# A change to a kernel

A Trainium2 kernel in raw Bass. Each change is traced through the code before it is run; then its result is given, and at the end why.

## The inputs

From the reference program:

~~~python
D_MODEL = 1024
BATCH = 1
SEQ = 1024
DEPTH = 2
CHUNK = 64
N_A = DEPTH // 2
N_B = DEPTH - N_A
HEAD_DIM = 64
H_A = D_MODEL // HEAD_DIM
D_ATT = H_A * HEAD_DIM
Q_BLOCK = 128
H_B = D_MODEL // HEAD_DIM
KV_B = 4
GROUP_B = H_B // KV_B
WINDOW = 128
N_WIN_CHUNKS = WINDOW // CHUNK
D_FF = 2816
CONV_W = 3
EPS = 1e-6
NEG = -1e30
kernel_name = "yoco_fox_swa_sink_convffn_adaln"
_drawn_inputs = setup_inputs
def setup_inputs(seed: int = 0) -> dict:
    key = jax.random.key(seed)
    ks = jax.random.split(key, 24)
    D = D_MODEL
    nrm = jax.random.normal
    f32 = jnp.float32
    return {
        "x": nrm(ks[0], (BATCH, SEQ, D), f32),
        "c": nrm(ks[1], (BATCH, D), f32),
        "ada_w": nrm(ks[2], (DEPTH, D, 6 * D), f32) * (0.5 * D ** -0.5),
        "ada_b": nrm(ks[3], (DEPTH, 6 * D), f32) * 0.02,
        "norm1_g": 1.0 + 0.02 * nrm(ks[4], (DEPTH, D), f32),
        "norm2_g": 1.0 + 0.02 * nrm(ks[5], (DEPTH, D), f32),
        "a_w_in": nrm(ks[6], (N_A, D, 3 * D_ATT + H_A), f32) * D ** -0.5,
        "a_b_f": 2.0 + 0.5 * nrm(ks[7], (N_A, H_A), f32),
        "a_w_o": nrm(ks[8], (N_A, D_ATT, D), f32) * D_ATT ** -0.5,
        "kv_ada_w": nrm(ks[9], (D, 2 * D), f32) * (0.5 * D ** -0.5),
        "kv_ada_b": nrm(ks[10], (2 * D,), f32) * 0.02,
        "kv_norm_g": 1.0 + 0.02 * nrm(ks[11], (D,), f32),
        "kv_w": nrm(ks[12], (D, 2 * KV_B * HEAD_DIM), f32) * D ** -0.5,
        "b_w_q": nrm(ks[13], (N_B, D, H_B * HEAD_DIM), f32) * D ** -0.5,
        "b_sinks": nrm(ks[14], (N_B, H_B), f32),
        "b_w_o": nrm(ks[15], (N_B, H_B * HEAD_DIM, D), f32) * (H_B * HEAD_DIM) ** -0.5,
        "ffn_w_up": nrm(ks[16], (DEPTH, D, 2 * D_FF), f32) * D ** -0.5,
        "ffn_conv_w": nrm(ks[17], (DEPTH, CONV_W, 2 * D_FF), f32) * CONV_W ** -0.5,
        "ffn_conv_b": nrm(ks[18], (DEPTH, 2 * D_FF), f32) * 0.02,
        "ffn_w_down": nrm(ks[19], (DEPTH, D_FF, D), f32) * D_FF ** -0.5,
        "final_g": 1.0 + 0.02 * nrm(ks[20], (D,), f32),
    }
def setup_inputs(seed=0):
    import zlib
    import numpy as np
    out = dict(_drawn_inputs(seed))
    spreads = {}
    factors = {'norm1_g': 8.0,
     'norm2_g': 6.618,
     'kv_ada_b': 8.0,
     'kv_norm_g': 8.0,
     'b_sinks': 4.38,
     'ffn_conv_b': 7.198,
     'final_g': 2.937}
    for name, (base, spread) in spreads.items():
        noise = np.random.default_rng([zlib.crc32(name.encode()), seed]).standard_normal(out[name].shape)
        drawn = base * np.exp(spread * noise) if base else spread * noise
        out[name] = __import__('jax').numpy.asarray(drawn.astype(out[name].dtype))
    for name, factor in factors.items():
        out[name] = (out[name] * factor).astype(out[name].dtype)
    return out
~~~

## The kernel

This version passes the check below. Parts that the changes do not touch are left out, as marked.

~~~python
from contextlib import ExitStack
import numpy as np
import concourse.bass as bass
from concourse import mybir
F32 = mybir.dt.float32
F32R = mybir.dt.float32r
ALU = mybir.AluOpType
ACT = mybir.ActivationFunctionType
P = 128
D = 1024
S = 1024
HALF = 512
KT = D // P
HD = 64
NH = D // HD
KV = 4
CH = 64
FF = 2816
FT = FF // P
NG = 4
EPS = 1e-6
NEG = -1e30
QSCALE = 1.0 / 8.0
W_ATT_A = 0
W_OUT_A = W_ATT_A + 6 * NG
W_FFN = [W_OUT_A + 8, 0]
W_KV = W_FFN[0] + 3 * FT
W_Q_B = W_KV + 4
W_OUT_B = W_Q_B + 8
W_FFN[1] = W_OUT_B + 8
W_TILES = W_FFN[1] + 3 * FT
RAW = 2
SPL = 3
M_SH1, M_SC1, M_G1, M_SH2, M_SC2, M_G2 = (8 * i for i in range(6))
M_L1 = 48
M_KV = 96
G_N1, G_N2, G_KV, G_FIN = 0, 16, 32, 40
TASKS = [(0, kb) for kb in range(4)] + [(1, kb) for kb in range(8)]
NT = len(TASKS)
LAG = 3
NP = 4
MAXIMA = [(i, 0) for i in range(8)] + [(i, 1) for i in range(4, 8)]
NM = len(MAXIMA)
MAX_V = [0, 0, 0, 3, 3, 3, 3, 0]
MAX_K = (1, 4, 7)
MAX_T = [[2, 1, 1, 1, 1, 1, 1, 2, 2, 0, 0, 0], [0, 0, 2, 1, 2, 1, 2, 1, 2, 1, 0, 0]]
MAX_T.append(MAX_T[0])
V_EARLY = 3
V_TASK = 4 * NT - V_EARLY
PREFACE = 16
FILL_1 = [2] * 16
FILL_1_FIRST = [2] * 8
FILL_2 = [0] * (2 * NT) + [1, 1, 1, 1, 1, 2] * 2 + [3, 2, 2, 2] * 2
PAIR_LOADS = {27: (0, 1, 2), 28: (3, 4), 30: (5,), 33: (6,)}
PAIR_SPLITS = {33: (0,), 34: (1,)}
PAIRS_BEHIND = list(range(2, 8))
OUT_BEHIND = list(range(7))
PAIRS = FT
NORMAL = 2
PRODUCTS = [("A11", "B11", 3), ("A12", "B21", 0), ("S1", "T1", 1), ("S2", "T2", 3), ("S4", "B22", 1),
            ("A22", "T4", 2), ("S3", "T3", 3)]
T_AT = {"T1": 0, "T3": 1, "T2": 2, "T4": 3}
BLOCKS = 4 * NORMAL + 9 * (PAIRS - NORMAL) + 4
ADA_PAIRS = list(range(3, 19))
def pair_block(p):
    return 4 * p if p < NORMAL else 4 * NORMAL + 9 * (p - NORMAL)
def pair_tile(p):
    return 2 * p if p < NORMAL else 2 * NORMAL + 3 * (p - NORMAL)
def last_block_of(t):
    if t < 2 * NORMAL:
        return [2, 3, 5, 7][t]
    if t >= 3 * FT - 2:
        return BLOCKS - 4 + 2 * (t - 3 * FT + 2) + 1
    return pair_block(NORMAL + (t - 2 * NORMAL) // 3) + [4, 5, 8][(t - 2 * NORMAL) % 3]
def half_block(it, half):
    p = 2 * it + 2 + half
    return pair_block(p) + 7 if p < PAIRS else BLOCKS - 4 + 2 * half
def up_count(layer, p, i):
    per_layer = 2 * NORMAL + 7 * (PAIRS - NORMAL)
    return per_layer * layer + (2 * p if p < NORMAL else 2 * NORMAL + 7 * (p - NORMAL)) + i + 1
def strassen_count(layer, p):
    return (PAIRS - NORMAL) * layer + p - NORMAL
def maxima_at(counts, at):
    a = sum(counts[:at])
    return range(a, a + counts[at])
def task_span(t):
    c, kb = TASKS[t]
    lo = max(kb * P, c * HALF)
    return lo, (c + 1) * HALF - lo
def qk_part(n):
    return (n % 2, n // 2) if n < 4 else (n % 4 // 2, n % 2)
def qk_pos(n):
    pair = n // 4
    if pair == 0:
        return 2 + n % 2
    return 6 * (pair // 2) + 4 * (pair % 2) + n % 4 // 2
def qk_steps(g, T):
    if T < 2 * NT:
        fill, done, first = (FILL_1, 0, 8 * g + 4) if g else (FILL_1_FIRST, PREFACE, 4)
    elif g < NG - 1:
        fill, done, first = FILL_2, 0, 8 * g + 8
    else:
        return []
    if T >= len(fill):
        return []
    a = done + sum(fill[:T])
    return [(first + i // KT, i % KT) for i in range(a, a + fill[T])]
def qk_done(g, T):
    return [n for n, k in (qk_steps(g, T - 1) if T else []) if k == KT - 1]
def program(nc, x_t, c_row, ada_t, mod_b, gains, w_stream, w_f, b_f, sinks, conv, ident, mask,
            stair, alibi, out_t):
    ctx = ExitStack()
    with ctx:
        base = (nc.sbuf_base + 63) // 64 * 64
        K_ = 1024
        def at(name, shape, dt, kb):
            return nc.alloc_sbuf_tensor_at(name, shape, dt, offset=base + int(kb * K_))
        def sem(name):
            return ctx.enter_context(nc.semaphore(name))
        H = at("H", [P, KT, 2, S], F32R, 0)
        Hf = at("Hf", [P, KT, 2, S], F32, 0)
        ada_raw0 = at("ada_raw0", [P, KT, 2, D], F32, 0)
        cb0 = at("cb0", [P, D], F32, 160)
        X = at("X", [P, KT, S], F32, 64)
        w_raw = at("w_raw", [P, RAW, 1024], F32, 96)
        w_spl = at("w_spl", [P, SPL, 2, 1024], F32R, 104)
        QS = [at(f"QS{i}", [P, 2, S], F32R, kb) for i, kb in enumerate((64, 80))]
        QM = [at(f"QM{i}", [P, 2, S], F32R, kb) for i, kb in enumerate((72, 88))]
        KS = [at(f"KS{i}", [P, 2, S], F32R, kb) for i, kb in enumerate((128, 144))]
        KL = [at(f"KL{i}", [P, 2, S], F32R, kb) for i, kb in enumerate((136, 152))]
        V = at("V", [P, KT, 2, 6, HD], F32R, 160)
        negF = at("negF", [P, 2, S], F32, 184)
        PH = [at(f"PH{i}", [P, HALF], F32R, 192 + 2 * i) for i in range(NP)]
        PF = [at(f"PF{i}", [P, HALF], F32, 200 + 2 * i) for i in range(NP)]
        PL = [at(f"PL{i}", [P, HALF], F32R, 200 + 2 * i) for i in range(NP)]
        O_st = at("O_st", [P, S], F32, 208)
        rec = at("rec", [P, HALF], F32, 212)
        ada_raw_o = at("ada_raw_o", [P, 2, 4, D], F32, 160)
        cbO = at("cbO", [P, D], F32, 204)
        O_rawA = at("O_rawA", [P, 4, S], F32, 128)
        wvg = at("wvg", [P, KT, 2, 272], F32R, 128)
        zb = at("zb", [P, 8, 16], F32, 205.5)
        za = at("za", [P, 8, 16], F32, 206)
        ze = at("ze", [P, 8, 16], F32, 206.5)
        zl = at("zl", [P, 8, 16], F32, 207)
        lf = at("lf", [P, 8, 16], F32, 207.5)
        wf_raw = at("wf_raw", [P, KT, 16], F32, 204)
        tri = at("tri", [P, P], F32, 204.5)
        mask_f = at("mask_f", [P, P], F32, 205)
        nF16 = at("nF16", [16, S], F32, 200)
        sq = at("sq", [P, 2, S], F32, 145)
        ss = at("ss", [P, S], F32, 156)
        rstd = at("rstd", [P, S], F32, 180)
        tn = at("tn", [P, 2, S], F32, 184)
        hf = at("hf", [P, 2, S], F32, 192)
        TB = at("TB", [P, 4, 2, 4, HALF], F32R, 128)
        TBf = at("TBf", [P, 4, 2, 4, HALF], F32, 128)
        tnF = at("tnF", [P, 2, S], F32, 192)
        rstdF = at("rstdF", [P, S], F32, 200)
        T13 = at("T13", [P, 2, HALF], F32, 204)
        T24 = at("T24", [P, 2, HALF], F32, 210)
        cV = at("cV", [P, 2, S], F32, 192)
        cG = at("cG", [P, S], F32, 200)
        sU = at("sU", [P, HALF], F32, 204)
        s5 = at("s5", [P, HALF], F32, 206)
        S3f = at("S3f", [P, HALF], F32, 208)
        ada_raw_f = at("ada_raw_f", [P, 2, HALF], F32, 210)
        cbF = at("cbF", [P, HALF], F32, 214)
        PAD = CH
        KSB = at("KSB", [P, KV, PAD + S], F32R, 128)
        KLB = at("KLB", [P, KV, PAD + S], F32R, 145)
        VB = at("VB", [P, 8, KV, 2, HD], F32R, 162)
        VBs = at("VBs", [P, 8, KV, 2, HD], F32R, 64)
        QB = at("QB", [P, 2, S // CH, 2, CH], F32R, 80)
        PB = [at(f"PB{i}", [P, 4, P], F32, kb) for i, kb in enumerate((178, 180, 196))]
        PTB = [at(f"PTB{i}", [P, 2, 512], F32R, kb) for i, kb in enumerate((182, 200))]
        bias_s = at("bias_s", [P, 8, P], F32, 186)
        O_stB = [at(f"O_stB{i}", [P, S], F32, kb) for i, kb in enumerate((190, 204))]
        O_tmpB = at("O_tmpB", [P, 4, CH], F32, 194)
        CB = 215.5
        mask_r = at("mask_r", [P, P], F32R, CB + 0.0)
        id_r = at("id_r", [P, P], F32R, CB + 0.5)
# ... lines 183 to 204 left out
        BK = [ctx.enter_context(nc.psum_tensor(f"bank{i}", [P, 4, HALF], F32)) for i in range(2)]
        def bank(i, lo=0, hi=HALF):
            return BK[i // 4][:, i % 4, lo:hi]
        def pair(i):
            return BK[i // 4][:, i % 4:i % 4 + 2, :].rearrange("p a b -> p (a b)")
        PV_BANK, PJ_BANK = 6, 7
        dO = nc.dram_tensor("scratch_o", [8, P, S], F32).ap()
        dX = nc.dram_tensor("scratch_x", [KT, P, S], F32).ap()
        dF = nc.dram_tensor("scratch_f", [16, S], F32).ap()
        dC = nc.dram_tensor("scratch_c", [1, D], F32).ap()
# ... lines 215 to 318 left out
        NORM_IN = [None, (wo_ev, 0), (dn_ev, 80), (wo_ev, 8), (dn_ev, 88 + 80)]
        MODS = [(G_N1, M_SC1, M_SH1), (G_N2, M_SC2, M_SH2), (G_KV, M_KV + 8, M_KV),
                (G_N1 + 8, M_L1 + M_SC1, M_L1 + M_SH1), (G_N2 + 8, M_L1 + M_SC2, M_L1 + M_SH2)]
        def tile_order(pos):
            return pos - 3 * FT * sum(pos >= w0 + 3 * FT for w0 in W_FFN)
        def block_at(layer, b, part, lo=0, hi=HALF):
            u = (W_FFN[layer] + b // 2) % SPL
            return w_spl[:, u, part, b % 2 * HALF + lo:b % 2 * HALF + hi]
        def raw_at(layer, tile, half):
            return w_raw[:, (W_FFN[layer] + tile) % RAW, half * HALF:half * HALF + HALF]
        def raw_value(layer, tile):
            return 16 * ((W_FFN[layer] + tile) // RAW + 1)
        def weight_source(layer, p, name):
            t = pair_tile(p)
            if name == "S3":
                return S3f[:]
            return raw_at(layer, t + (name in ("S1", "A22")), int(name in ("A12", "S4", "A22")))
        def hid_at(it, s, part):
            if it == FT // 2 - 1:
                return TB[:, 2, part, 2 * s:2 * s + 2, :]
            return H[:, 2 * s:2 * s + 2, part, HALF:S]
        def hf_at(k):
            return TBf[:, k % 4, 0, 2 * (k // 4):2 * (k // 4) + 2, :].rearrange("p a b -> p (a b)")
        def q_bank(hp, hh):
            return 6 + hh if hp else hh
# ... lines 344 to 346 left out
            def load(pos, u, free):
                if free is not None:
                    sp.wait_ge(w_ready, free)
                sp.dma_start(w_raw[:, u % RAW, :], w_stream[pos]).then_inc(raw_in[u % RAW], 16)
# ... lines 351 to 413 left out
            def tile(pos):
                for layer, w0 in enumerate(W_FFN):
                    if 0 <= pos - (w0 + 3 * FT) < SPL:
                        pool.wait_ge(b_used, BLOCKS * (layer + 1) - 6 + 2 * (pos - (w0 + 3 * FT)) + 2)
                        split(pos, pos, 16 * (pos // RAW + 1), None)
                        return
                split(pos, pos, 16 * (pos // RAW + 1), tile_order(pos) - SPL + 1)
            def ffn(layer):
                w0, n0 = W_FFN[layer], BLOCKS * layer
                def low(b, src):
                    pool.wait_ge(b_hi, n0 + b + 1)
                    for q in (0, 256):
                        last = pool.tensor_tensor(block_at(layer, b, 1, q, q + 256), src[:, q:q + 256],
                                                  block_at(layer, b, 0, q, q + 256).bitcast(F32), ALU.subtract)
                    last.then_inc(b_ready, 1)
                def blocks(dst, x, y, op):
                    for q in (0, 256):
                        last = pool.tensor_tensor(dst[:, q:q + 256], x[:, q:q + 256], y[:, q:q + 256], op)
                    last.then_inc(s_sum, 1)
                def raw(t):
                    pool.wait_ge(raw_in[(w0 + t) % RAW], raw_value(layer, t))
# ... lines 435 to 478 left out
        def _(pe):
# ... lines 480 to 488 left out
            def h_cols(lo, n):
                return lambda k, part: H[:, k, part, lo:lo + n]
            def w_tile(u):
                return lambda k, part: w_spl[:, u % SPL, part, k * P:k * P + P]
            def over_partitions(src, first, last_one, release=0, released=w_used):
                for hh in range(2):
                    last = pe.matmul(bank(hh), ones[:], src[:, hh * HALF:hh * HALF + HALF], start=first, stop=last_one)
                    if hh == 0 and release:
                        last.then_inc(released, release)
                last.then_inc(sum_ps, 1)
            def square_sum(n, release=0, released=w_used):
                pe.wait_ge(ss_done, 7 * n)
                over_partitions(ss, True, False, release, released)
                pe.wait_ge(sq_done, 8 * n + 8)
                over_partitions(sq[:, 1], False, True)
# ... lines 504 to 550 left out
            def v_step(g, tt, between=True):
# ... lines 552 to 555 left out
                else:
                    pe.wait_ge(v_lo, 8 * g + tt - 1)
                maxima = list(maxima_at(MAX_V, tt)) if between else []
                for k in range(KT):
                    last = product(bank(6 + tt % 2, 0, 256), lambda k, a: H[:, k, a, tt * P:tt * P + P],
# ... lines 561 to 593 left out
            def turn_max(h):
                pe.wait_ge(nm_done, 3 * h + 3)
                pe.transpose(bank(0, 0, P)[0:16], nmx[h % 2][:], id_f[:]).then_inc(mt_ps, 1)
# ... lines 597 to 651 left out
            for g in range(NG):
# ... lines 653 to 656 left out
                for T in range(4 * NT):
                    hl, t = T // NT, T % NT
                    score(g, T)
                    if T >= LAG:
                        value(g, T - LAG)
                    maxima = list(maxima_at(MAX_T[hl], t)) if hl < 3 else []
                    steps = qk_steps(g, T)
                    while maxima or steps:
# ... lines 665 to 674 left out
            def out_step(layer, m, k, release=0):
                for hh in range(2):
                    last = product(bank(4 + 2 * ((m + layer) % 2) + hh), w_tile([W_OUT_A, W_OUT_B][layer] + m),
                                   h_cols(hh * HALF, HALF), [k], release=release * (hh == 0))
                if k == KT - 1:
                    last.then_inc(wo_ps, 1)
            def out_tile(layer, m):
                pe.wait_ge(w_ready, tile_order([W_OUT_A, W_OUT_B][layer] + m) + 1)
                if m >= 2:
                    pe.wait_ge(wo_ev, 8 * layer + m - 1)
                for k in range(KT):
                    if m == 0:
                        pe.wait_ge(o_lo, 8 * layer + k + 1)
                    out_step(layer, m, k, int(k == 0 and m > 0))
            def out_first(ks):
                for k in ks:
                    if k == 0:
                        pe.wait_ge(w_ready, tile_order(W_OUT_B) + 1)
                        pe.wait_ge(qB_lo, 16)
                    pe.wait_ge(o_lo, 8 + k + 1)
                    out_step(1, 0, k, int(k == 0))
            def out_two():
                out_first(OUT_BEHIND)
                pe.wait_ge(w_ready, tile_order(W_OUT_B + 1) + 1)
                pe.wait_ge(o_addB, 64)
                for k in range(KT - 1):
                    out_step(1, 1, k)
                out_first([KT - 1])
                out_step(1, 1, KT - 1, 1)
            def ffn(layer):
                w0, n0 = W_FFN[layer], BLOCKS * layer
                used = [0]
                def first_of(mm):
                    if used[0]:
                        mm.then_inc(b_used, used[0])
                    used[0] = 0
# ... lines 711 to 753 left out
                        if name == "S4":
                            pe.wait_ge(u_copy, 4 * n + 2)
                        if name == "S3":
                            pe.wait_ge(u_copy, 4 * n + 3)
                        for k in range(4):
                            if right in T_AT:
                                mov = lambda y: TB[:, k, y, T_AT[right], :]
                            else:
                                k0, h0 = 4 * (right[1] == "2"), HALF * (right[2] == "2")
                                mov = lambda y: H[:, k0 + k, y, h0:h0 + HALF]
                            last = three(bank(b), pair_block(p) + i, k, mov, k == 0 and name in ("A11", "A12", "S1", "A22"),
                                         k == 3, k == 0)
                        last.then_inc(up_ps, 1)
                        used[0] = 1
                def down(it, half):
                    b = half_block(it, half)
                    pe.wait_ge(b_ready, n0 + b + 2)
                    for m in range(4 * half, 4 * half + 4):
                        if it == 0 and m == 0:
                            pe.wait_ge(cv2, 2 * FT * layer + 4)
                        elif it or m >= 2:
                            pe.wait_ge(dn_ev, 88 * layer + 8 * it + m - 1)
                        for hh in range(2):
                            for s in range(2):
                                if m + hh == 0:
                                    pe.wait_ge(hid_lo, FT * layer + 2 * it + s + 1)
                                last = three(bank(4 + 2 * (m % 2) + hh), b + s, m % 4,
                                             lambda y: hid_at(it, s, y)[:, hh, :], s == 0, s == 1, m % 4 + hh + s == 0)
                        last.then_inc(dn_ps, 1)
                    used[0] = 2
                first_pair()
                second_pair()
                for p in range(NORMAL, PAIRS):
                    it, half = (p - NORMAL) // 2, p % 2
                    seven(p)
                    down(it, half)
                down(FT // 2 - 1, 0)
                down(FT // 2 - 1, 1)
                return used[0]
            for m in range(8):
                out_tile(0, m)
            square_sum(1, 1)
            square_sum(2, ffn(0), b_used)
            pe.wait_ge(w_ready, tile_order(W_KV + 1) + 1)
            for k in range(KT):
                pe.wait_ge(h_lo, 16 + k + 1)
                for n in range(4):
                    last = product(bank(n), w_tile(W_KV + n // 2), h_cols((n % 2) * HALF, HALF), [k])
                    if k == KT - 1:
                        last.then_inc(kb_ps, 1)
            for k in range(KT):
                if k % 4 == 0:
                    pe.wait_ge(w_ready, tile_order(W_KV + 2 + k // 4) + 1)
                for tt in range(8):
                    for a, b in ((0, 0), (0, 1), (1, 0)):
                        last = pe.matmul(bank(4 + tt // 2, tt % 2 * 256, tt % 2 * 256 + 256),
                                         H[:, k, a, tt * P:tt * P + P],
                                         w_spl[:, (W_KV + 2 + k // 4) % SPL, b, (k % 4) * 256:(k % 4) * 256 + 256],
                                         start=(k == 0 and a + b == 0 and tt % 2 == 0),
                                         stop=(k == KT - 1 and a == 1), skip_group_check=True)
                        if k % 4 == 0 and tt + a + b == 0:
                            last.then_inc(w_used, 1 if k else 2)
                last.then_inc(vk_ps, 1)
            def q_quarter(hp, qd):
                if qd == 0:
                    pe.wait_ge(w_ready, tile_order(W_Q_B + hp) + 1)
                if qd % 2 == 0 and 2 * hp + qd // 2 >= 2:
                    pe.wait_ge(qB_lo, 2 * hp + qd // 2 - 1)
                for k in range(4 * (qd % 2), 4 * (qd % 2) + 4):
                    if hp == 0 and qd < 2:
                        pe.wait_ge(h_lo, 24 + k + 1)
                    last = product(bank(q_bank(hp, qd // 2)), w_tile(W_Q_B + hp), h_cols(qd // 2 * HALF, HALF), [k],
                                   release=int(qd == 0 and k == 0))
                if qd % 2:
                    last.then_inc(qB_ps, 1)
            def scores_b(u):
                hp, qd = u // 4, u % 4
                if qd == 0:
                    pe.wait_ge(qB_lo, 2 * hp + 2)
                if u >= 2:
                    pe.wait_ge(sB_read, u - 1)
                for j in range(4):
                    n = 4 * qd + j
                    q = QB[:, hp % 2, n, :, :].rearrange("p e q -> p (e q)")
                    pe.matmul(bank(u % 2, j * P, j * P + P), q, KSB[:, hp // 2, n * CH:n * CH + P],
                              start=True, stop=False)
                    last = pe.matmul(bank(u % 2, j * P, j * P + P), q, KLB[:, hp // 2, n * CH:n * CH + P],
                                     start=False, stop=True)
                last.then_inc(sB_ps, 1)
            def turn_b(u):
                pe.wait_ge(pB, u + 1)
                if u >= 2:
                    pe.wait_ge(ptB_lo, u - 1)
                for j in range(4):
                    last = pe.transpose(bank(2 + u % 2, j * P, j * P + P), PB[u % 3][:, j, :], id_f[:])
                last.then_inc(tB_ps, 1)
            def values_b(u):
                hp, qd = u // 4, u % 4
                g = hp // 2
                pe.wait_ge(ptB_lo, u + 1)
                if u >= 2:
                    pe.wait_ge(o_addB, 2 * (u - 1))
                for j in range(4):
                    n = 4 * qd + j
                    v = (VB if n % 2 else VBs)[:, n // 2, g, :, :].rearrange("p a b -> p (a b)")
                    for part in range(2):
                        last = pe.matmul(bank(4 + u % 2, j * P, j * P + P), v, PTB[u % 2][:, part, j * P:j * P + P],
                                         start=(part == 0), stop=(part == 1))
                last.then_inc(pvB_ps, 1)
            pe.wait_ge(kb_lo, 2)
            for qd in range(4):
                q_quarter(0, qd)
            pe.wait_ge(kb_lo, 8)
            q_quarter(1, 0)
            for u in range(35):
                if u < 32:
                    scores_b(u)
                if u == 3:
                    pe.wait_ge(vs_in, 48)
                if 2 <= u <= 33:
                    turn_b(u - 2)
                if u >= 3:
                    values_b(u - 3)
                if u < 27:
                    q_quarter((u + 1) // 4 + 1, (u + 1) % 4)
            out_two()
            for m in range(2, 8):
                out_tile(1, m)
            square_sum(3, 1)
            ffn(1)
            square_sum(4)
        @block.scalar
        def _(act):
            def squares(n):
                def one(k):
                    if n == 0:
                        act.wait_ge(x_in[k // 2], 16)
                    else:
                        s_, v_ = NORM_IN[n]
                        act.wait_ge(s_, v_ + k + 1)
                    if k >= 2:
                        act.wait_ge(ss_done if n else sum_ps, 7 * (n - 1) + k - 1 if n else k - 1)
                    nc.scalar.activation(sq[:, k % 2], X[:, k], ACT.Square).then_inc(sq_done, 1)
                return one
            def root(n):
                dst = rstdF if n in (1, 3) else rstd
                nc.scalar.preload_act_table_set("natural_log_exp_and_others")
                act.wait_ge(sum_ps, 8 + 2 * n)
                nc.scalar.activation(dst[:], pair(0), ACT.Ln, bias=eps_s[:], scale=1.0 / D).then_inc(rt_done, 1)
                act.wait_ge(rt_done, n + 1)
                nc.scalar.activation(dst[:], dst[:], ACT.Exp, scale=-0.5).then_inc(rs_done, 1)
            def modulate(hn, used=None):
                sh = MODS[hn][2]
                for k in range(KT):
                    act.wait_ge(t_done, 8 * hn + k + 1)
                    if k >= 2 and hn not in (1, 4):
                        act.wait_ge(h_lo, 8 * hn + k - 1)
                    a, b = coef[:, 8 * hn + k:8 * hn + k + 1], mods[:, sh + k:sh + k + 1]
                    dst, src = (hf_at(k), tnF[:, k % 2]) if hn in (1, 4) else (hf[:, k % 2], tn[:, k % 2])
                    nc.scalar.activation(dst, src, ACT.Identity, scale=a, bias=b)
                    if used is not None:
                        act.wait_ge(used, k + 1)
                    nc.scalar.activation(H[:, k, 0], src, ACT.Identity, scale=a, bias=b).then_inc(h_hi, 1)
            act.dma_start(cb0[:], c_row[0:1, :].partition_broadcast(P)[:, 0, :]).then_inc(c_in, 16)
            for dst, src in ((modb, mod_b), (gain, gains), (id_f, ident), (bf_s, b_f), (sink_s, sinks), (conv_s, conv)):
                act.dma_start(dst[:], src).then_inc(const_in, 16)
            for dst, src in ((wf_raw, w_f), (tri, stair[:, 0:P]), (mask_f, mask)):
                act.dma_start(dst[:], src).then_inc(gate_in, 16)
            act.wait_ge(c_in, 16)
            nc.scalar.activation(cb0[:], cb0[:], ACT.Silu).then_inc(cact_done, 1)
            act.wait_ge(cact_done, 1)
            act.dma_start(dC, cb0[0:1, :]).then_inc(c_out, 16)
            act.wait_ge(set_done, 1)
            act.wait_ge(const_in, 16 * 6)
            nc.scalar.activation(id_r[:], id_f[:], ACT.Copy).then_inc(id_done, 1)
            for k in range(8):
                squares(0)(k)
            root(0)
            act.wait_ge(gate_in, 48)
            nc.scalar.activation(mask_r[:], mask_f[:], ACT.Copy)
            nc.scalar.activation(wvg[:, :, 0, 256:272], wf_raw[:], ACT.Copy).then_inc(const_r, 1)
            modulate(0)
            def load_negf(h):
                act.dma_start(negF[:, h % 2, :], dF[h:h + 1, :].partition_broadcast(P)[:, 0, :]
                              ).then_inc(nf_in[h % 2], 16)
            def load_ada(m):
                if m < 8:
                    if m >= 2:
                        act.wait_ge(ada_step, ADA_1 + 4 * (m - 1))
                    act.dma_start(ada_raw_o[:, m % 2], ada_t.rearrange("b p k -> p b k")[:, M_G1 + m:M_G2 + m + 1:8]
                                  ).then_inc(adao_in[m % 2], 16)
            def qk_high(n, e):
                pp, (is_k, hh) = n // 4 % 2, qk_part(n)
                act.wait_ge(qk_ps, n + 1)
                rows = bank(4 + n if n < 4 else 6 + n % 2)[64 * e:64 * e + 64]
                cols = slice(hh * HALF, hh * HALF + HALF)
                if is_k:
                    nc.scalar.activation(KS[pp][64:128, e, cols], rows, ACT.Copy)
                    nc.scalar.activation(KS[pp][0:64, e, cols], rows, ACT.Copy).then_inc(qk_hi, 1)
                else:
                    nc.scalar.activation(QM[pp][0:64, e, cols], rows, ACT.Copy, scale=QSCALE)
                    nc.scalar.activation(QS[pp][0:64, e, cols], rows, ACT.Copy, scale=QSCALE).then_inc(qk_hi, 1)
            def v_high(g, j):
                b, tt = (6 + j % 2, j) if g else ((4 + j) % 8, (4 + j) % 8)
                act.wait_ge(v_ps, 8 * g + (j if g else tt) + 1)
                if g:
                    act.wait_ge(pv_ps, 4 * NT * g - 7 + j)
                nc.scalar.activation(V[:, tt, :, 0:3:2, :], bank(b, 0, 256).rearrange("p (a e d) -> p a e d", a=2, e=2),
                                     ACT.Copy).then_inc(v_hi, 1)
            def exp_task(g, T):
                h, n_task = 4 * g + T // NT, 4 * NT * g + T
                c, kb = TASKS[T % NT]
                n = task_span(T % NT)[1]
                act.wait_ge(s_ps, n_task + 1)
                if n_task >= NP:
                    act.wait_ge(pv_ps, n_task - NP + 1)
                nc.scalar.activation(PF[n_task % NP][:, 0:n], bank(4 + n_task % 2, 0, n), ACT.Exp,
                                     bias=negFT[:, kb, h:h + 1]).then_inc(p_exp, 1)
            def high_task(g, T):
                n_task = 4 * NT * g + T
                n = task_span(T % NT)[1]
                act.wait_ge(p_exp, n_task + 1)
                nc.scalar.activation(PH[n_task % NP][:, 0:n], PF[n_task % NP][:, 0:n], ACT.Copy).then_inc(p_hi, 1)
            def log_sums(chunk):
                h, c = chunk // 2, chunk % 2
                act.wait_ge(pv_ps, NT * h + 4 + 8 * c)
                if chunk >= 2:
                    act.wait_ge(o_add, chunk - 1)
                e = h % 2
                nc.scalar.activation(rec[64 * c:64 * c + 64, :], bank(2 + chunk % 2)[64 - 64 * e:128 - 64 * e],
                                     ACT.Ln).then_inc(o_ln, 1)
            def inverse_sums(chunk):
                c = chunk % 2
                act.wait_ge(o_ln, chunk + 1)
                nc.scalar.activation(rec[64 * c:64 * c + 64, :], rec[64 * c:64 * c + 64, :], ACT.Exp,
                                     scale=-1.0).then_inc(o_rec, 1)
            def send_head(h):
                act.wait_ge(o_add, 2 * (h + 1))
                e = h % 2
                act.dma_start(dO[h // 2, 64 * e:64 * e + 64, :], O_st[64 * e:64 * e + 64, :]).then_inc(o_out[e], 16)
            def behind(g, T):
                for chunk in range(8 * g, 8 * g + 7):
                    step = T - NT * (chunk // 2 - 4 * g) - 3 - 8 * (chunk % 2)
                    if step == LAG + 1:
                        log_sums(chunk)
                    if step == LAG + 2:
                        inverse_sums(chunk)
                    if step == LAG + 5 and chunk % 2 and chunk < 2 * 14:
                        send_head(chunk // 2)
            def load_o(k):
                for e in range(2):
                    act.wait_ge(o_out[e], 16 * (k + 1))
                act.dma_start(O_rawA[:, k % 4], dO[k]).then_inc(o_in[k % 4], 16)
            def o_high(k):
                act.wait_ge(o_in[k % 4], 16 * (k // 4 + 1))
                nc.scalar.activation(H[:, k, 0], O_rawA[:, k % 4], ACT.Copy).then_inc(o_hi, 1)
# ... lines 1010 to 1084 left out
                def t_high(kk, which):
                    act.wait_ge(tt_f, 12 * layer + 3 * kk + (1 if which == 0 else 3))
                    nc.scalar.activation(TB[:, kk, 0, 2 * which:2 * which + 2, :], (T13, T24)[which][:],
                                         ACT.Copy).then_inc(tt_hi, 1)
# ... lines 1089 to 1106 left out
                def next_high(p, i):
                    if p + 1 < PAIRS:
                        block_high(p + 1, i)
                    elif i < 4:
                        block_high(p, 9 + i)
                def u_copy_of(p, i, dst, b, sums):
                    act.wait_ge(up_ps, up_count(layer, p, i))
                    if sums:
                        act.wait_ge(c_sum, sums)
                    nc.scalar.activation(dst[:], bank(b), ACT.Copy).then_inc(u_copy, 1)
# ... lines 1117 to 1124 left out
                def silu(p):
                    act.wait_ge(cv2, 2 * (FT * layer + p) + 1)
                    nc.scalar.activation(cG[:], cG[:], ACT.Silu).then_inc(silu_done, 1)
# ... lines 1128 to 1165 left out
                    def load(i):
                        if ADA_PAIRS[0] <= p <= ADA_PAIRS[-1] + 1:
                            load_ada(8 * (p - ADA_PAIRS[0]) + i + 2)
                    if p == ADA_PAIRS[0]:
                        load_ada(0)
                        load_ada(1)
                    block_high(p, 4)
                    block_high(p, 5)
                    if p > ADA_PAIRS[0]:
                        load(-2)
                        load(-1)
                    if p == NORMAL:
                        act.wait_ge(tt_lo, 8 * layer + 8)
                    u_copy_of(p, 0, sU, 3, n)
                    block_high(p, 6)
                    load(0)
                    if p % 2 == 0:
                        high((p - 2) // 2, 0)
                        high((p - 2) // 2, 1)
                    block_high(p, 7)
                    u_copy_of(p, 2, s5, 1, None)
                    block_high(p, 8)
                    load(1)
                    load(2)
                    u_copy_of(p, 3, sU, 3, n + 1)
                    next_high(p, 0)
                    next_high(p, 1)
                    act.wait_ge(c_sum, n + 2)
                    tap(p, 0, pair(0))
                    load(3)
                    next_high(p, 2)
                    u_copy_of(p, 6, sU, 3, n + 2)
                    load(4)
                    if p == PAIRS - 1:
                        high(FT // 2 - 1, 0)
                    else:
                        next_high(p, 3)
                    act.wait_ge(c_sum, n + 4)
                    tap(p, 1, pair(2))
                    silu(p)
                    load(5)
                block_high(PAIRS - 1, 12)
                high(FT // 2 - 1, 1)
            squares(1)(7)
            root(1)
            modulate(1)
            ffn(0)
            for k in range(8):
                squares(2)(k)
            act.dma_start(dX.rearrange("k p s -> p k s"), X[:]).then_inc(x_out, 16)
            root(2)
            modulate(2)
            for n in range(4):
                act.wait_ge(kb_ps, n + 1)
                for e in range(2):
                    rows = bank(n)[64 * e:64 * e + 64]
                    gk = 2 * (n // 2) + e
                    cols = slice(PAD + n % 2 * HALF, PAD + n % 2 * HALF + HALF)
                    nc.scalar.activation(KSB[64:128, gk, cols], rows, ACT.Copy)
                    last = nc.scalar.activation(KSB[0:64, gk, cols], rows, ACT.Copy)
                last.then_inc(kb_hi, 1)
            modulate(3, vk_ps)
            act.wait_ge(vk_ps, 8)
            for b in range(4):
                nc.scalar.activation(VB[:, 2 * b:2 * b + 2, :, 0, :],
                                     bank(4 + b).rearrange("p (t h d) -> p t h d", t=2, h=4),
                                     ACT.Copy).then_inc(kb_hi, 1)
            act.wait_ge(x_out, 16)
            act.wait_ge(h_lo, 32)
            act.wait_ge(kb_lo, 8)
            act.dma_start(VBs[64:128].bitcast(F32), VB[0:64].bitcast(F32)).then_inc(vs_in, 16)
            act.dma_start(VBs[0:64, 1:8].bitcast(F32), VB[64:128, 0:7].bitcast(F32)).then_inc(vs_in, 16)
            act.dma_start(bias_s[:], alibi).then_inc(vs_in, 16)
            def q_high(hp, hh):
                act.wait_ge(qB_ps, 2 * hp + hh + 1)
                for e in range(2):
                    rows = bank(q_bank(hp, hh))[64 * e:64 * e + 64].rearrange("p (n q) -> p n q", q=CH)
                    last = nc.scalar.activation(QB[0:64, hp % 2, 8 * hh:8 * hh + 8, e, :], rows, ACT.Copy,
                                                scale=QSCALE)
                last.then_inc(qB_hi, 1)
            q_high(0, 0)
            q_high(0, 1)
            def send_pair(hp):
                act.wait_ge(o_addB, 8 * hp + 8)
                for e in range(2):
                    act.dma_start(dO[hp, 64 * e:64 * e + 64, :], O_stB[hp % 2][64 * e:64 * e + 64]
                                  ).then_inc(o_outB[hp % 2][e], 16)
            def load_pair(k):
                if k == 0:
                    act.wait_ge(qB_ps, 16)
                for e in range(2):
                    act.wait_ge(o_outB[k % 2][e], 16 * (k // 2 + 1))
                act.dma_start(Hf[:, k, 1], dO[k]).then_inc(ob_in[k], 16)
            def pair_high(k):
                act.wait_ge(ob_in[k], 16)
                nc.scalar.activation(H[:, k, 0], Hf[:, k, 1], ACT.Copy).then_inc(o_hi, 1)
            for u in range(35):
                if 2 <= u <= 33:
                    v = u - 2
                    act.wait_ge(tB_ps, v + 1)
                    if v >= 2:
                        act.wait_ge(pvB_ps, v - 1)
                    nc.scalar.activation(PTB[v % 2][:, 0], bank(2 + v % 2), ACT.Copy).then_inc(ptB_hi, 1)
                if u >= 7 and u % 4 == 3:
                    send_pair(u // 4 - 1)
                if u >= 3:
                    v = u - 3
                    act.wait_ge(pvB_ps, v + 1)
                    for e in range(2):
                        if 2 * v + e >= 2:
                            act.wait_ge(o_addB, 2 * v + e - 1)
                        src = bank(4 + v % 2)[64 - 64 * e:128 - 64 * e].rearrange("p (n e q) -> p n e q", e=2, q=CH)
                        nc.scalar.activation(O_tmpB[64 * e:64 * e + 64], src[:, :, e, :], ACT.Copy).then_inc(o_tmpB, 1)
                if u < 32:
                    hp = u // 4
                    act.wait_ge(mB, u + 1)
                    for j in range(4):
                        nc.scalar.activation(PB[u % 3][:, j, :], PB[u % 3][:, j, :], ACT.Exp,
                                             bias=nmB[:, u % 2, j:j + 1], accum_out=dnB[:, u % 2, j:j + 1])
                    nc.scalar.activation(esB[:, u % 2], nmB[:, u % 2], ACT.Exp,
                                         bias=sink_s[:, hp:hp + 1]).then_inc(expB, 1)
                if u < 27 and u % 2 == 0:
                    q_high((u + 1) // 4 + 1, (u + 1) % 4 // 2)
                for k in PAIR_LOADS.get(u, ()):
                    load_pair(k)
                for k in PAIR_SPLITS.get(u, ()):
                    pair_high(k)
            send_pair(7)
            for k in PAIRS_BEHIND[:2]:
                pair_high(k)
            load_pair(7)
            for k in PAIRS_BEHIND[2:-1]:
                pair_high(k)
            for j in range(4):
                act.dma_start(X[:, 2 * j:2 * j + 2], dX.rearrange("k p s -> p k s")[
                    :, 2 * j:2 * j + 2]).then_inc(x_in[j], 16)
            pair_high(7)
            for k in range(8):
                squares(3)(k)
            root(3)
            modulate(4)
            ffn(1)
            for k in range(8):
                squares(4)(k)
            root(4)
            for k in range(8):
                act.wait_ge(t_done, 40 + k + 1)
                if k >= 2:
                    act.wait_ge(y_out[k % 2], 16 * (k // 2))
                nc.scalar.activation(hf[:, k % 2], tn[:, k % 2], ACT.Copy,
                                     scale=gain[:, G_FIN + k:G_FIN + k + 1]).then_inc(y_done, 1)
                act.wait_ge(y_done, k + 1)
                act.dma_start(out_t[k], hf[:, k % 2]).then_inc(y_out[k % 2], 16)
            for e in range(2):
                act.wait_ge(y_out[e], 64)
        @block.vector
        def _(dve):
            V_ = nc.vector
            def add_squares(n):
                def one(k):
                    dve.wait_ge(sq_done, 8 * n + k + 1)
                    if k == 0:
                        V_.tensor_copy(ss[:], sq[:, 0]).then_inc(ss_done, 1)
                    else:
                        dve.wait_ge(ss_done, 7 * (n - 1) + k)
                        V_.tensor_tensor(ss[:], ss[:], sq[:, k % 2], ALU.add).then_inc(ss_done, 1)
                return one
            def coefficients(hn):
                gc, sc, _ = MODS[hn]
                V_.scalar_tensor_tensor(coef[:, 8 * hn:8 * hn + 8], mods[:, sc:sc + 8], 1.0, gain[:, gc:gc + 8],
                                        ALU.add, ALU.mult)
            def scaled(hn, k, free):
                if k >= 2:
                    dve.wait_ge(free, (8 * hn if hn < 5 else 0) + k - 1)
                dst, by = (tnF, rstdF) if hn in (1, 4) else (tn, rstd)
                V_.tensor_tensor(dst[:, k % 2], X[:, k], by[:], ALU.mult).then_inc(t_done, 1)
            def low(hn, k):
                dve.wait_ge(h_hi, 8 * hn + k + 1)
                src = hf_at(k) if hn in (1, 4) else hf[:, k % 2]
                V_.tensor_tensor(H[:, k, 1], src, H[:, k, 0].bitcast(F32), ALU.subtract).then_inc(h_lo, 1)
            def modulate(hn):
                for k in range(KT + 1):
                    if k < KT:
                        scaled(hn, k, h_hi)
                    if k:
                        low(hn, k - 1)
            def row_dot(raw, cb, begin, col):
                V_.tensor_tensor_reduce(raw, raw, cb, 1.0, begin, ALU.mult, ALU.add, col).then_inc(ada_step, 1)
            def mod_row(raw, cb, b):
                row_dot(raw, cb, modb[:, b:b + 1], mods[:, b:b + 1])
            V_.memset(eps_s[:], EPS)
            V_.memset(one_s[:], 1.0)
            V_.memset(ones[:], 1.0).then_inc(set_done, 1)
            dve.wait_ge(cact_done, 1)
            dve.wait_ge(id_done, 1)
            def first_mods(kt):
                dve.wait_ge(ada0_in[kt], 16)
                for i in range(2):
                    mod_row(ada_raw0[:, kt, i], cb0[:], KT * i + kt)
                dve.wait_ge(ada_step, 2 * kt + 2)
                V_.scalar_tensor_tensor(coef[:, kt:kt + 1], mods[:, M_SC1 + kt:M_SC1 + kt + 1], 1.0,
                                        gain[:, G_N1 + kt:G_N1 + kt + 1], ALU.add, ALU.mult)
            for k in range(KT + 1):
                if k < KT:
                    first_mods(k)
                    if k == 0:
                        dve.wait_ge(rs_done, 1)
                    scaled(0, k, h_hi)
                if k == 0:
                    dve.wait_ge(const_r, 1)
                    V_.tensor_tensor(wvg[:, :, 1, 256:272], wf_raw[:], wvg[:, :, 0, 256:272].bitcast(F32),
                                     ALU.subtract).then_inc(vg_in, 1)
                if k:
                    low(0, k - 1)
            V_.tensor_tensor(sel[0:16, :], id_f[0:16, 0:8], id_f[0:16, 8:16], ALU.add)
            for b in range(2):
                V_.memset(QM[b][64:128].bitcast(F32), 0.0)
            def v_low(g, j):
                b, tt = (6 + j % 2, j) if g else ((4 + j) % 8, (4 + j) % 8)
                dve.wait_ge(v_hi, 8 * g + j + 1)
                V_.tensor_tensor(V[:, tt, :, 3:6:2, :], bank(b, 0, 256).rearrange("p (a e d) -> p a e d", a=2, e=2),
                                 V[:, tt, :, 0:3:2, :].bitcast(F32), ALU.subtract).then_inc(v_lo, 1)
            dve.wait_ge(v_ps, 8)
            for b in range(2):
                V_.tensor_tensor(zb[:, 4 * b:4 * b + 4, :], BK[b][:, :, 256:272],
                                 bf_s[:, None, :].to_broadcast([P, 4, 16]), ALU.add).then_inc(z_v, 1)
            dve.wait_ge(z_v, 2)
            V_.scalar_tensor_tensor(za[:], zb[:], -1.0, zb[:], ALU.mult, ALU.max).then_inc(z_v, 1)
            v_low(0, 0)
            v_low(0, 1)
            dve.wait_ge(z_v, 3)
            V_.tensor_scalar(zb[:], zb[:], 0.0, None, ALU.min).then_inc(z_v, 1)
            dve.wait_ge(z_v, 4)
            dve.wait_ge(z_a, 2)
            V_.tensor_tensor(lf[:], zb[:], zl[:], ALU.subtract).then_inc(z_v, 1)
            for j in range(2, 8):
                v_low(0, j)
            def qk_low(n, e):
                pp, (is_k, hh) = n // 4 % 2, qk_part(n)
                dve.wait_ge(qk_hi, 2 * n + e + 1)
                rows = bank(4 + n if n < 4 else 6 + n % 2)[64 * e:64 * e + 64]
                cols = slice(hh * HALF, hh * HALF + HALF)
                if is_k:
                    V_.tensor_tensor(KL[pp][0:64, e, cols], rows, KS[pp][0:64, e, cols].bitcast(F32),
                                     ALU.subtract).then_inc(qk_lo, 1)
                else:
                    V_.scalar_tensor_tensor(QS[pp][64:128, e, cols], rows, QSCALE, QS[pp][0:64, e, cols].bitcast(F32),
                                            ALU.mult, ALU.subtract).then_inc(qk_lo, 1)
            def row_max(h, c):
                i, half = MAXIMA[c]
                k0 = half * HALF
                n = min(HALF, (i + 1) * P - k0)
                dve.wait_ge(m_ps, NM * h + c + 1)
                if c == 0:
# ... lines 1420 to 1432 left out
            def max_rows(h):
                dve.wait_ge(mt_ps, h + 1)
                V_.tensor_tensor(QM[h // 2 % 2][64:80, h % 2, :].rearrange("p (i q) -> p i q", i=8),
                                 bank(0, 0, P)[0:16][:, None, :].to_broadcast([16, 8, P]),
                                 sel[0:16, :, None].to_broadcast([16, 8, P]), ALU.mult).then_inc(m_rows, 1)
            def low_task(g, T):
                n_task = 4 * NT * g + T
                n = task_span(T % NT)[1]
                dve.wait_ge(p_hi, n_task + 1)
                V_.tensor_tensor(PL[n_task % NP][:, 0:n], PF[n_task % NP][:, 0:n], PH[n_task % NP][:, 0:n].bitcast(F32),
                                 ALU.subtract).then_inc(p_lo, 1)
            def normalize(chunk):
                h, c = chunk // 2, chunk % 2
                e = h % 2
                dve.wait_ge(o_rec, chunk + 1)
                if c == 0 and h >= 2:
                    dve.wait_ge(o_out[e], 16 * (h // 2))
                V_.tensor_tensor(O_st[64 * e:64 * e + 64, c * HALF:c * HALF + HALF], bank(2 + chunk % 2)[64 * e:64 * e + 64],
                                 rec[64 * c:64 * c + 64, :], ALU.mult).then_inc(o_add, 1)
            def behind(g, T):
                for chunk in range(8 * g, 8 * g + 7):
                    if T - NT * (chunk // 2 - 4 * g) - 3 - 8 * (chunk % 2) == LAG + 3:
                        normalize(chunk)
            def mods_of_tile(m):
                dve.wait_ge(adao_in[m % 2], 16 * (m // 2 + 1))
                if m == 0:
                    dve.wait_ge(cbo_in, 16)
                for i in range(4):
                    mod_row(ada_raw_o[:, m % 2, i], cbO[:], M_G1 + KT * i + m)
            def o_low(k):
                dve.wait_ge(o_hi, k + 1)
                V_.tensor_tensor(H[:, k, 1], O_rawA[:, k % 4], H[:, k, 0].bitcast(F32), ALU.subtract).then_inc(o_lo, 1)
# ... lines 1465 to 1560 left out
                def gated(p):
                    dve.wait_ge(silu_done, FT * layer + p + 1)
                    dve.wait_ge(cv2, 2 * (FT * layer + p) + 2)
                    V_.tensor_tensor(cV[:, p % 2], cV[:, p % 2], cG[:], ALU.mult).then_inc(prod, 1)
                def low_part(it, s):
                    dve.wait_ge(hid_hi, FT * layer + 2 * it + s + 1)
                    V_.tensor_tensor(hid_at(it, s, 1), cV[:, s].rearrange("p (a b) -> p a b", a=2),
                                     hid_at(it, s, 0).bitcast(F32), ALU.subtract).then_inc(hid_lo, 1)
                def sum_of(p, i, copies, b, op, kept):
                    dve.wait_ge(up_ps, up_count(layer, p, i))
                    dve.wait_ge(u_copy, 4 * strassen_count(layer, p) + copies)
                    if op == ALU.subtract:
                        V_.tensor_tensor(bank(b), kept[:], bank(b), op).then_inc(c_sum, 1)
                    else:
                        V_.tensor_tensor(bank(b), bank(b), kept[:], op).then_inc(c_sum, 1)
                def residual(it, m):
                    dve.wait_ge(dn_ps, d0 + 8 * it + m + 1)
                    if it:
                        dve.wait_ge(dn_ev, d0 + 8 * it + m - 7)
                    V_.scalar_tensor_tensor(X[:, m], pair(4 + 2 * (m % 2)), mods[:, gc + m:gc + m + 1], X[:, m],
                                            ALU.mult, ALU.add).then_inc(dn_ev, 1)
                def half_residual(p, i):
                    residual((p - NORMAL) // 2, 4 * (p % 2) + i)
                def mod_half(j):
                    b, half = M_L1 + j % 64, j // 64
                    dve.wait_ge(adaf_in[j % 2], 16 * (j // 2 + 1))
                    if j % 64 == 0:
                        dve.wait_ge(cbf_in, 16 * (half + 1))
                    first = mods_a[:, j % 64:j % 64 + 1]
                    row_dot(ada_raw_f[:, j % 2], cbF[:], first if half else modb[:, b:b + 1], mods[:, b:b + 1] if half else first)
# ... lines 1591 to 1598 left out
                    def step(i):
                        if with_ada:
                            mod_half(8 * (p - ADA_PAIRS[0]) + i)
# ... lines 1602 to 1663 left out
            def q_low(hp, hh):
                dve.wait_ge(qB_hi, 2 * hp + hh + 1)
                ch = slice(8 * hh, 8 * hh + 8)
                for e in range(2):
                    rows = bank(q_bank(hp, hh))[64 * e:64 * e + 64].rearrange("p (n q) -> p n q", q=CH)
                    last = V_.scalar_tensor_tensor(QB[64:128, hp % 2, ch, e, :], rows, QSCALE,
                                                   QB[0:64, hp % 2, ch, e, :].bitcast(F32), ALU.mult, ALU.subtract)
                last.then_inc(qB_lo, 1)
# ... lines 1672 to 1674 left out
            def pair_low(k):
                dve.wait_ge(o_hi, 8 + k + 1)
                V_.tensor_tensor(H[:, k, 1], Hf[:, k, 1], H[:, k, 0].bitcast(F32), ALU.subtract).then_inc(o_lo, 1)
            for u in range(35):
# ... lines 1679 to 1711 left out
                if u >= 3:
# ... lines 1713 to 1717 left out
                    for e in range(2):
# ... lines 1719 to 1721 left out
                        V_.tensor_tensor(dst, src[:, :, e, :], O_tmpB[64 * e:64 * e + 64], ALU.add).then_inc(o_addB, 1)
                for k in PAIR_SPLITS.get(u, ()):
                    pair_low(k)
            for k in PAIRS_BEHIND:
                pair_low(k)
            out_proj(1)
# ... lines 1728 to 1734 left out
INPUTS = ["x_t", "c_row", "ada_t", "mod_b", "gains", "w_stream", "w_f", "b_f", "sinks", "conv",
# ... lines 1736 to 1739 left out
    def stationary(w, m):
        return w[:, m * P:m * P + P].reshape(KT, P, P).transpose(1, 0, 2).reshape(P, 1024)
    def moving(w, n0):
        t = w[:, n0:n0 + 256].reshape(2, 4, P, 256).transpose(0, 2, 1, 3).reshape(2, P, 1024)
        return [t[0], t[1]]
# ... lines 1745 to 1788 left out
def kernel(**inputs):
# ... lines 1790 to 1794 left out
    for name in INPUTS:
        v = np.ascontiguousarray(laid[name])
        arrays[f"in_{name}"] = v
        args.append(nc.dram_tensor(f"in_{name}", v.shape, mybir.dt.from_np(v.dtype), kind="ExternalInput").ap())
    args.append(nc.dram_tensor("out_0", (KT, P, S), F32, kind="ExternalOutput").ap())
# ... lines 1800 to 1803 left out
~~~

## The check

Each version is built for the chip and then run in the instruction-level simulator with its race detector on. The run must end, and the outputs must be finite and agree with the reference within bounds. A version can fail by a data race, a semaphore race, a deadlock, NaN or inf, wrong values, a read of memory that it has not written, or a refusal by the build. The simulator fills memory that was never written with NaN and refuses most reads of bytes that still belong to an earlier tile. The race detector takes semaphore waits and drains, with what follows from them, as order. Queue order serves between TensorE's matmuls and transposes, except in the row-tile case below; on another engine it does not order a compute instruction's write after an earlier compute instruction's read, whatever the distance. It also counts as data races, when nothing orders them, two engines on one PSUM bank and 32-partition quadrant, reads included; two matmuls from different row tiles of one tiling mode into one bank and quadrant; and two Pool instructions in which different Q7 cores both read or both write the same 16 partitions, the cores being counted from each operand's start partition. A wait on an engine's compute instruction covers its earlier compute instructions. Most reads of SBUF or PSUM bytes last written under another tensor's name are refused, padding included.

## Change 1, to the kernel above

~~~diff
--- before.py
+++ after.py
@@ -52,9 +52,10 @@
 FILL_1_FIRST = [2] * 8
 FILL_2 = [0] * (2 * NT) + [1, 1, 1, 1, 1, 2] * 2 + [3, 2, 2, 2] * 2
 PAIR_LOADS = {27: (0, 1, 2), 28: (3, 4), 30: (5,), 33: (6,)}
-PAIR_SPLITS = {33: (0,), 34: (1,)}
-PAIRS_BEHIND = list(range(2, 8))
-OUT_BEHIND = list(range(7))
+PAIR_SPLITS = {28: (0,), 29: (1,), 30: (2,), 31: (3,), 32: (4,), 33: (5,)}
+OUT_BESIDE = {30: (0,), 31: (1,), 32: (2,), 33: (3,), 34: (4, 5)}
+PAIRS_BEHIND = [6, 7]
+OUT_BEHIND = [6]
 PAIRS = FT
 NORMAL = 2
 PRODUCTS = [("A11", "B11", 3), ("A12", "B21", 0), ("S1", "T1", 1), ("S2", "T2", 3), ("S4", "B22", 1),
@@ -876,6 +877,7 @@
                     values_b(u - 3)
                 if u < 27:
                     q_quarter((u + 1) // 4 + 1, (u + 1) % 4)
+                out_first(OUT_BESIDE.get(u, ()))
             out_two()
             for m in range(2, 8):
                 out_tile(1, m)
@@ -1291,7 +1293,7 @@
                 for k in PAIR_SPLITS.get(u, ()):
                     pair_high(k)
             send_pair(7)
-            for k in PAIRS_BEHIND[:2]:
+            for k in PAIRS_BEHIND[:-1][:2]:
                 pair_high(k)
             load_pair(7)
             for k in PAIRS_BEHIND[2:-1]:
~~~

### Trace

1. The diff, in its order.
 - `PAIR_SPLITS` grows from {33: 0, 34: 1} to pairs 0..5 at trips 28..33. It steers ACT `pair_high` and DVE `pair_low`, so H[:, k], Hf[:, k, 1], `o_hi`, `o_lo`.
 - `OUT_BESIDE` is new: k = 0..5 at PE trips 30, 31, 32, 33, 34, 34.
 - `PAIRS_BEHIND` becomes [6, 7] and `OUT_BEHIND` becomes [6].
 - PE calls `out_first(OUT_BESIDE.get(u, ()))` at the end of each trip: banks 6 and 7, `w_ready`, `qB_lo`, `o_lo`, `w_used`.
 - The ACT tail iterates `PAIRS_BEHIND[:-1][:2]`.

2. Is each k split once and in order? ACT in the loop does 0..5. After `send_pair(7)`, `[6,7][:-1][:2]` is [6]; then comes `load_pair(7)`, `PAIRS_BEHIND[2:-1]` is empty, and last `pair_high(7)`. DVE does 0..5, then 6 and 7. `pair_low(k)` waits `o_hi` >= 8+k+1, from 9 to 16, met by one engine's increments in order. PE takes 0..5 beside the loop, 6 in `out_first(OUT_BEHIND)`, and 7 in `out_first([KT - 1])`. All eight k appear once.

3. Is each pair loaded before its split? Loads are 0,1,2 at 27; 3,4 at 28; 5 at 30; 6 at 33; 7 in the tail. Splits: 0 at 28, 2 at 30, 3 at 31, 5 at 33, 6 after the loop. Each load stands earlier on the ACT queue, and `act.wait_ge(ob_in[k], 16)` supplies completion on a semaphore of that k alone. Pair 5's load wants `o_outB[1]` >= 48; sends 1, 3, 5 are at trips 11, 19, 27. Pair 6 wants `o_outB[0]` >= 64; sends 0, 2, 4, 6 end at trip 31. These values can be reached.

4. Does an early write to H meet a q projection still reading it? The last `q_quarter` is at u=26: hp = 27//4+1 = 7, qd = 3. It raises `qB_ps` to 16. `load_pair(0)` at trip 27 begins with `act.wait_ge(qB_ps, 16)`, so every later ACT copy into H[:, k, 0] follows it, and DVE writes of H[:, k, 1] follow by `o_hi`. The new trip 28 split is closed by that wait.

5. The in-place low part: `pair_low` writes H[:, k, 1] where Hf[:, k, 1] lay. ACT's read of Hf precedes `o_hi`, which DVE waits for. PE reads H[:, k, 0] and H[:, k, 1], both last written under H, after `pe.wait_ge(o_lo, 8 + k + 1)`. The DMA for pair 6 at trip 33 touches slice 6 only, while PE reads at most slice 5. No overlap and no foreign name appears.

6. Banks during the new matmuls. For layer 1, m=0, `4 + 2 * ((0 + 1) % 2) + hh` gives 6 and 7. Within trips 30..34 scores use 0,1, turns 2,3, values 4,5. Previous users of 6 and 7 are q banks for hp >= 1; `pe.wait_ge(qB_lo, 16)` covers DVE's last read and, behind `qB_hi`, ACT's. The accumulation stays open over several trips, but clearing of written-bits is per bank and quadrant according to the Trainium skill's PSUM page, so starts in banks 0..5 leave it alone. `product` is not printed; it was already called with a single k per step.

7. m=1 uses banks 4 and 5. `pe.wait_ge(o_addB, 64)` still stands before `out_step(1, 1, 0)`, and `out_first([6])` has waited `o_lo` >= 15, which covers k 0..6. The X reload into 64..96 KiB follows ACT's `pvB_ps` >= 32 wait of trip 34, so VBs and QB are finished with.

8. Can the waits form a circle? PE trip 30 needs `o_lo` 9, from the end of DVE trip 28, which needs ACT trip 28: `mB` 29, `tB_ps` 27, `pvB_ps` 26. PE gives the last two at trip 28. Middle: PE 32, k=2, needs trip 30 of both. Last: PE 34, k=5, needs DVE and ACT trip 33, with `tB_ps` 32 and `pvB_ps` 31, both from PE trip 33; that trip's own `out_first` needs only DVE trip 31. PE has always issued scores, turns and values of its trip before the new wait. ACT reaches `pair_high(5)` after `load_pair(6)`, whose send waited `o_addB` 56, from DVE trip 30. No edge points forward. Parts of the DVE trip are left out; two trips of slack absorb a lookahead of one, and at PE 34 all scores and turns are issued.

9. Weights: `w_ready` for W_OUT_B is now wanted at trip 30. By `tile_order(pos) - SPL + 1`, its slot needs Q tile 5 released, done when tile 6 starts; PE started tile 7 at u=23. The k=0 release now frees Q tile 7, last read at u=26. The rest of the pool queue and `split` are left out, so pool's other work in this stretch is not seen. Tile W_OUT_B+1 still releases with `out_step(1, 1, KT - 1, 1)` after W_OUT_B's last read.

10. Weighing: no fault was found. The riskiest new access is ACT's and DVE's rewriting of H at trip 28 beside the running attention, closed by `act.wait_ge(qB_ps, 16)`; next is banks 6 and 7, closed by `qB_lo` 16. The residue is a hidden pool or DVE ordering. The forecast is that it passes.

Verdict before the run: it passes the check (chance of passing: 90 in 100).

### Result

The version passed the check. It also gave the right result on a Trainium2 chip.

## Why change 1 passed

A near version deadlocked:

~~~text
DeadlockException: Deadlock detected!
simulate(): machine quiescent with 40 timeline(s) still parked — deadlock:
  core 0 I-12048: parked on SemWait { wait: SyncWait { sync_type: semaphore, id: 184, ant_name: Some("o_lo"), wait_mode: sem_ge_imm, wait_value: Some(16), wait_reg: None }, receive_overhead_ns: 29 }
  core 0 I-19286: parked on SemWait { wait: SyncWait { sync_type: semaphore, id: 182, ant_name: Some("ob_in7"), wait_mode: sem_ge_imm, wait_value: Some(16), wait_reg: None }, receive_overhead_ns: 8 }
[cut]
~~~

From that version to this one:

~~~diff
--- before.py
+++ after.py
@@ -1294,5 +1294,5 @@
                     pair_high(k)
             send_pair(7)
-            for k in PAIRS_BEHIND[:2]:
+            for k in PAIRS_BEHIND[:-1][:2]:
                 pair_high(k)
             load_pair(7)
~~~

The easiest place to break is the ACT tail. `PAIRS_BEHIND` is now [6, 7], and pair 7 is loaded only by `load_pair(7)`, after `send_pair(7)`. With `PAIRS_BEHIND[:-1][:2]` the loop before that load runs `pair_high(6)` alone, and `pair_high(7)` follows the load.

The near version kept `PAIRS_BEHIND[:2]`. On the shortened list that slice is [6, 7], so ACT reached `act.wait_ge(ob_in[7], 16)` ahead of its own `load_pair(7)`, the only incrementer of `ob_in[7]`. The message shows this wait (`ob_in7`, value 16). It also shows `o_lo` parked at 16, the 8+7+1 that `out_first([KT - 1])` needs on PE and that DVE gives only after pair 7's high part. Before the change the same slice took pairs 2 and 3 from `range(2, 8)`, both loaded inside the loop.

The rule comes from the code: a wait on one queue cannot stand before the only instruction on that queue that satisfies it.

The other moved accesses hold. The first load waits `qB_ps` 16 before H is rewritten. Banks 6 and 7 wait `qB_lo` 16, while trips 30 to 34 use banks 0 to 5. Every k waits its own `o_lo`.

The trace in hindsight. The forecast was right. Step 2 decided it by expanding `[6,7][:-1][:2]` to [6] and placing `load_pair(7)` before `pair_high(7)`; step 3 tied each split to its own `ob_in[k]`. Step 8's circle check recounts correctly, for instance `tB_ps` 27 and `pvB_ps` 26 at trip 28, and `o_addB` 56 from DVE trip 30. Steps 8 and 9 rested partly on left-out DVE and pool lines; the pass settles in the simulator that these cause no deadlock or race here, and the chip run gave the right result.

To carry over. When a list of deferred work is shortened, expand every slice taken of it at each use, and check that each item's wait still comes after the load on the same queue that satisfies it.
